# A change to a kernel

A Trainium2 kernel in raw Bass. Each change is traced through the code before it is run; then its result is given, and at the end why.

## The inputs

From the reference program:

~~~python
D_MODEL = 1024
BATCH = 1
SEQ = 256
DEPTH = 2
SGU_CHUNK = 128
SGU_GROUPS = 4
SGU_WIDTH = 512
SGU_GROUP_W = SGU_WIDTH // SGU_GROUPS
SSM_WIDTH = 512
SSM_GROUP = 16
SSM_GROUPS = SSM_WIDTH // SSM_GROUP
SSM_STATE = 64
DT_MIN = 0.001
DT_MAX = 0.1
ATT_HEADS = 8
HEAD_DIM = 64
ATT_WIDTH = ATT_HEADS * HEAD_DIM
MOBA_BLOCK = 256
MOBA_TOPK = 3
Q_CHUNK = 128
N_BRANCH = 3
IN_COLS = 2 * SGU_WIDTH + SSM_WIDTH + 3 * ATT_WIDTH + N_BRANCH * D_MODEL
D_FF = -(-8 * D_MODEL // (3 * 256)) * 256
DN_ALPHA = (2 * DEPTH) ** 0.25
DN_BETA = (8 * DEPTH) ** -0.25
LN_EPS = 1e-5
NEG_INF = -1e30
DEPTH_2 = 1
CTX_LEN = 256
GRID_W = 64
H_M = 8
D_HM = 64
W_M = H_M * D_HM
H_R = 8
D_HR = 64
W_R = H_R * D_HR
MIX_W = W_M + W_R
W_LORA = 64
A_LORA = 64
G_LORA = 128
CONV_K = 3
CONV_CH = 2 * W_M + 3 * W_R
SECTION_WIDTHS = (W_M, W_M, W_R, W_R, W_R, W_M, W_M, 4 * H_M, W_LORA, W_LORA, A_LORA, G_LORA)
IN_COLS_2 = sum(SECTION_WIDTHS)
CHUNK = 64
N_GROUPS = 4
E_PER_GROUP = 8
def setup_inputs(seed=0):
    out = dict(first_inputs(seed))
    for name, value in second_inputs(seed + 1).items():
        if name != "x":
            out[name + "_2"] = value
    return out
def setup_inputs(seed=0):
    import zlib
    import numpy as np
    out = dict(_drawn_inputs(seed))
    spreads = {}
    factors = {'sgu_ln_g': 5.478,
     'sgu_ln_b': 7.02,
     'sgu_b': 4.491,
     'ssm_lambda_re': 64.0,
     'ssm_lambda_im': 28.896,
     'ssm_log_dt': 27.24,
     'ssm_b_re': 37.44,
     'ssm_b_im': 35.856,
     'ssm_c_re': 23.56,
     'ssm_c_im': 30.296,
     'glu_b': 25.149,
     'm_bias_i_2': 3.523,
     'm_norm_w_2': 3.095,
     'r_kk_2': 35.754,
     'r_ka_2': 3.331,
     'r_norm_w_2': 3.056,
     'r_norm_b_2': 14.485,
     'ln2_b_2': 2.823,
     'rt_g_b_2': 4.578,
     'rt_e_b_2': 12.711}
    for name, (base, spread) in spreads.items():
        noise = np.random.default_rng([zlib.crc32(name.encode()), seed]).standard_normal(out[name].shape)
        drawn = base * np.exp(spread * noise) if base else spread * noise
        out[name] = jnp.asarray(drawn.astype(out[name].dtype))
    for name, factor in factors.items():
        out[name] = (out[name] * factor).astype(out[name].dtype)
    return out
~~~

## The kernel

This version passes the check below. Parts that the changes do not touch are left out, as marked.

~~~python
import math
from contextlib import ExitStack
import numpy as np
import concourse.bass as bass
from concourse import mybir
ALU = mybir.AluOpType
ACT = mybir.ActivationFunctionType
AX_X = mybir.AxisListType.X
F32 = mybir.dt.float32
P = 128
D = 1024
DC = D // P
# ... lines 13 to 15 left out
BANK = 512
BANKS = 8
# ... lines 18 to 31 left out
SLOT = 4096
# ... lines 33 to 36 left out
DMAS = {"w13": 2, "pair_in": 2}
PAIR_SLOTS = 4
# ... lines 39 to 46 left out
    keys = [("xT", q) for q in range(4)] + [("vec", 0), ("wT", 0), ("CT", 0), ("CT", 1)]
# ... lines 48 to 83 left out
class Tickets:
    def __init__(self, phases, pick, n, counted=lambda ph, key: 1):
        self.at, base = {}, [0] * n
        for ph in phases:
# ... lines 88 to 98 left out
            base = [x + ph.times * y for x, y in zip(base, per)]
    def value(self, key, it, ago=0):
# ... lines 101 to 103 left out
class Chain:
    def __init__(self, sem, base=0, it=0, per=0):
        self.sem, self.base, self.it, self.per, self.n = sem, base, it, per, 0
    def count(self):
        self.n += 1
        return self.it * self.per + (self.base + self.n)
    def end(self, times=1):
        assert times == 1 or self.per == self.n, f"a run of the body has {self.n} steps"
        return self.base + times * self.n
class Kit:
    def __init__(self, nc, ctx, phases, events):
        self.closes = {g: u for ph in phases for g, u in ph.closes.items()}
        self.banks = Tickets(phases, lambda ph: ph.groups, BANKS)
        self.fills = Tickets(phases, lambda ph: ph.groups, BANKS, lambda ph, key: key not in ph.closes)
        ring = [ph for ph in phases if ph.name != "pairs"]
        pairs = [ph for ph in phases if ph.name == "pairs"]
        self.ring = Tickets(ring, lambda ph: ph.units, SLOTS)
        self.landings = Tickets(ring, lambda ph: ph.units, SLOTS, lambda ph, key: DMAS.get(key[0], 1))
        own = Tickets(pairs, lambda ph: ph.units, PAIR_SLOTS)
        self.ring.at |= {key: (SLOTS + b, first, per) for key, (b, first, per) in own.at.items()}
        own = Tickets(pairs, lambda ph: ph.units, PAIR_SLOTS, lambda ph, key: DMAS.get(key[0], 1))
        self.landings.at |= {key: (SLOTS + b, first, per) for key, (b, first, per) in own.at.items()}
        sem = lambda name: ctx.enter_context(nc.semaphore(name))
        self.bank_filled = [sem(f"bank{b}_filled") for b in range(BANKS)]
        self.bank_drained = [sem(f"bank{b}_drained") for b in range(BANKS)]
        self.slot_landed = [sem(f"slot{s}_landed") for s in range(SLOTS + PAIR_SLOTS)]
        self.slot_used = [sem(f"slot{s}_used") for s in range(SLOTS + PAIR_SLOTS)]
        self.sync_steps, self.tensor_steps = sem("sync_steps"), sem("tensor_steps")
        self.per = dict(events)
        self.sem = {name: sem(name) for name in events}
        self.psum = ctx.enter_context(nc.psum_tensor("psum", [P, BANKS, BANK], F32))
# ... lines 135 to 140 stand in the diff
        if key in self.closes:
            return self.ring.value(self.closes[key], it, ago)[1] + 1
        return self.fills.value(key, it, ago)[1]
    def empty(self, key):
        return self.bank_drained[self.banks.at[key][0]]
    def empty_count(self, key, it=0):
        return self.banks.value(key, it)[1]
    def drained_count(self, key, it=0, ago=0):
        return self.banks.value(key, it, ago)[1] + 1
    def used_up(self, key):
        return self.slot_used[self.ring.at[key][0]]
    def free_count(self, key, it=0):
# ... lines 153 to 155 left out
    def landed_count(self, key, it=0):
# ... lines 157 to 162 left out
    def count(self, name, it=0, n=None):
        unit = 16 if name.startswith("dma_") else 1
        n = self.per[name] if n is None else n
        return it * (self.per[name] * unit) + n * unit
# ... lines 167 to 172 left out
def layer_sync(sp, K, A):
    with sp.Fori(0, DEPTH) as l:
        one = bass.ds(l, 1)
        def par(dst, src, name="dma_params"):
# ... lines 177 to 184 left out
        for nat, src in ((K.b_nat_re, A["ssm_b_re"]), (K.b_nat_im, A["ssm_b_im"])):
# ... lines 186 to 188 left out
        for nat, src in ((K.c_nat_re, A["ssm_c_re"]), (K.c_nat_im, A["ssm_c_im"])):
# ... lines 190 to 199 left out
        src = {"glu_w": A["glu_w"], "w_a": A["w_branch_a"], "w_b": A["w_branch_b"], "w_c": A["w_branch_c"]}
        for kind, c in filter(None, layer_units()):
# ... lines 202 to 211 left out
            elif kind == "w_out":
                if c == 0:
                    sp.wait_ge(K.empty(("y", 3)), K.drained_count(("y", 3), l))
                    sp.sem_inc(K.sync_steps, 1)
                    for i, vec in enumerate((A["ln1_g"], A["ln1_b"], A["ln2_g"], A["ln2_b"])):
                        sp.dma_start(K.ln_rows[:, i, :], vec[one, :].broadcast_to([P, D])).then_inc(K.sem["dma_ln"], 16)
# ... lines 218 to 232 left out
def layer_tensor(pe, K):
# ... lines 234 to 236 left out
    pairs = cols(T)
    with pe.Fori(0, DEPTH) as l:
# ... lines 239 to 277 left out
        bank = K.bank(("vec", 0))
# ... lines 279 to 282 left out
        bank = K.bank(("wT", 0))
# ... lines 284 to 298 left out
        for i, nat in enumerate((K.bbar_re, K.bbar_im)):
            pe.wait_ge(K.empty(("BT", i)), K.empty_count(("BT", i), l))
# ... lines 301 to 303 left out
            ins.then_inc(K.full(("BT", i)), 1)
        project("q", 3)
        def state_inputs(n):
            b, j0 = n // 2, 2 * (n % 2)
            if n == 0:
                for i in range(2):
                    pe.wait_ge(K.empty(("BT", i)), K.drained_count(("BT", i), l))
# ... lines 311 to 434 left out
        banks = {(tt, hf): K.bank(("f2", tt, hf)) for tt in range(TT) for hf in range(2)}
# ... lines 436 to 450 left out
def layer_scalar(act, K):
    with act.Fori(0, DEPTH) as l:
        def drain(key, dst, fn=ACT.Copy, src=lambda bank: bank, **kw):
            act.wait_ge(K.full(key), K.full_count(key, l))
            act.activation(dst, src(K.bank(key)), fn, **kw).then_inc(K.empty(key), 1)
        pairs = lambda bank: bank.rearrange("p (k n) -> p k n", k=2)
        for q in range(4):
            drain(("xT", q), K.xT[:, 2 * q:2 * q + 2, :], src=pairs)
# ... lines 459 to 464 left out
        for i in range(2):
            drain(("ssm", i), K.zssm[:, 2 * i:2 * i + 2, :], src=pairs)
# ... lines 467 to 472 left out
        for i in range(2):
            drain(("u", i), K.uT[:, 2 * i:2 * i + 2, :], ACT.Gelu_apprx_tanh, src=pairs)
        for i, dst in enumerate((K.bT_re, K.bT_im)):
            act.wait_ge(K.full(("BT", i)), K.full_count(("BT", i), l))
# ... lines 477 to 479 left out
            ins.then_inc(K.empty(("BT", i)), 1)
        act.wait_ge(K.sem["v_var"], K.count("v_var", l))
        act.activation(K.v_std, K.v_mv[:, :, 1], ACT.Sqrt).then_inc(K.sem["v_std"], 1)
        for i in range(2):
            drain(("q", i), K.qT[:, 2 * i:2 * i + 2, :], src=pairs)
# ... lines 485 to 492 left out
        K.link_act = Chain(K.act_done, 0, l, ACT_LINKS)
        rotation(0)
        rotation(1)
        for i in range(2):
            drain(("k", i), K.kT[:, 2 * i:2 * i + 2, :], src=pairs)
        for tt in range(TT):
            drain(("av", tt), K.av[:, tt, :])
        for n in range(HEADS):
# ... lines 501 to 508 left out
            for g in GATES_WITH[n]:
                drain(("gate", g), K.gates[:, 2 * g:2 * g + 2, :], ACT.Sigmoid, src=pairs)
# ... lines 511 to 529 left out
        for q in range(4):
            drain(("x1T", q), K.xT[:, 2 * q:2 * q + 2, :], src=pairs)
# ... lines 532 to 538 left out
def layer_gpsimd(pool, K):
    with pool.Fori(0, DEPTH) as l:
        link = Chain(K.pool_done, 0, l, POOL_LINKS)
# ... lines 542 to 546 left out
        def angles(n):
# ... lines 548 to 550 left out
            pool.tensor_tensor(out, K.token.unsqueeze(1).broadcast_to([P, 2, T]),
                                    K.sv[:, 3, 2 * n:2 * n + 2].unsqueeze(2).broadcast_to([P, 2, T]), ALU.mult).then_inc(link.sem, 1)
# ... lines 553 to 590 left out
def layer_vector(dve, K):
    with dve.Fori(0, DEPTH) as l:
        link = Chain(K.dve_done, 0, l, 0)
        link.per = K.dve_links
        V, sv = K.vec, K.sv
        tt_op, ts_op = dve.tensor_tensor, dve.tensor_scalar
        dve.wait_ge(K.sem["dma_params"], K.count("dma_params", l))
        dve.tensor_copy(K.vrows[64:64 + ST, :].rearrange("t (g p) -> t g p", g=2),
                                 K.dtrow[64:64 + ST, :].unsqueeze(2).broadcast_to([ST, 2, 64])).then_inc(K.sem["dt_row"], 1)
# ... lines 600 to 663 left out
        def stats(src, mv, st, n):
            for i in range(n):
                dve.bn_stats(st[:, i, :], src[:, i * BANK:(i + 1) * BANK]).then_inc(link.sem, 1)
# ... lines 667 to 669 left out
            dve.bn_aggr(mv, st[:, 0:n, :].rearrange("p a b -> p (a b)")).then_inc(link.sem, 1)
# ... lines 671 to 744 left out
        pairs = lambda bank: bank.rearrange("p (k n) -> p k n", k=2)
# ... lines 746 to 764 left out
        def norm(name, key, row, last):
# ... lines 766 to 775 left out
            for tt in range(TT):
# ... lines 777 to 787 left out
                elif tt == TT - 1:
                    ins.then_inc(K.sem[last], 1)
# ... lines 790 to 793 left out
        for c in range(FFN_UNITS):
            dve.wait_ge(K.empty(("f1", c)), K.drained_count(("f1", c), l))
            dve.wait_ge(K.full(("f3", c)), K.full_count(("f3", c), l))
            tt_op(K.hT[:, 2 * c:2 * c + 2, :], pairs(K.silu[:, c % 2, :]), pairs(K.bank(("f3", c))), ALU.mult).then_inc(K.empty(("f3", c)), 1)
        norm("x2", "f2", 2, "x_in")
        link.end(DEPTH)
S_ALL = 2 * T
SB = S_ALL // P
HH = 8
ZS = 2
Z0 = 32
CH = 64
HP = HH // 2
# ... lines 807 to 821 left out
    keys = [("bvec", 0)]
# ... lines 823 to 842 left out
CHUNKS = S_ALL // CH
LAT = T // CH
def wkv_groups():
    keys = []
    for c in range(CHUNKS + 1):
# ... lines 848 to 852 left out
        for z in range(ZS):
            if c < CHUNKS:
                keys += [("t1", c, z), ("t2", c, z)]
            if c > LAT:
                keys += [("y", c - 1, z)]
            if 0 < c < CHUNKS:
                keys += [("st", c - 1, z)]
        if c == CHUNKS:
            break
        for n in range(1, LEVELS + 1):
            for z in range(ZS):
                if n < LEVELS:
                    keys += [("pw", n, c, z)]
                if n > 1:
                    keys += [("iv", n, c, z)]
# ... lines 868 to 874 stand in the diff
    keys = [(k, hp) for k in ("ym", "yv") for hp in range(HP)] + [("g1", i) for i in range(2)]
    keys += [("out2", tt, hf) for hf in range(2) for tt in range(TT)] + [("h2T", q) for q in range(4)]
    keys += [("rt", tt) for tt in range(TT)] + [("h2", tt, hf) for tt in range(TT) for hf in range(2)]
    return keys + [("g2", i) for i in range(2)] + [("pos", tt) for tt in range(TT)]
def tail_closes():
# ... lines 880 to 890 left out
    keys = [("in", 0), ("xg", 0), ("xg", 1), ("hidT", 0), ("in", 1), ("down", 0), ("hidT", 1), ("putT", 0), ("down", 1)]
# ... lines 892 to 951 left out
def mid_tensor(pe, K):
    ident = K.ident
    def product(out, pairs_, last=None):
        for i, (a, b) in enumerate(pairs_):
            ins = pe.matmul(out, a, b, start=i == 0, stop=i == len(pairs_) - 1)
        if last:
            ins.then_inc(K.full(last), 1)
# ... lines 959 to 962 left out
    bank = K.bank(("bvec", 0))
# ... lines 964 to 1004 left out
    bank = K.bank(("lw", 0))
    product(bank, [(w[:, kc, 32:160], K.hsT[:, kc, :]) for kc in range(DC)], ("lw", 0))
    pe.wait_ge(K.empty(("la", 0)), K.empty_count(("la", 0)))
    bank = K.bank(("la", 0))
    product(bank[0:64, :], [(w[:, kc, 160:224], K.hsT[:, kc, :]) for kc in range(DC)], ("la", 0))
    pe.wait_ge(K.empty(("lg", 0)), K.empty_count(("lg", 0)))
    bank = K.bank(("lg", 0))
# ... lines 1012 to 1034 left out
        bank = K.bank(("al", c))
# ... lines 1036 to 1045 left out
        bank = K.bank(("gl", i))
# ... lines 1047 to 1055 left out
        bank = K.bank(("ss", c))
# ... lines 1057 to 1062 left out
        bank = K.bank(("mv", i))
# ... lines 1064 to 1068 left out
        bank = K.bank(("bs", i))
# ... lines 1070 to 1072 left out
    bank = K.bank(("gT", 0))
    n = Z0 + HH
    for i in range(SB):
        ins = pe.transpose(bank[:, i * n:(i + 1) * n], K.g_row[0:n, i * P:(i + 1) * P], ident[0:n, 0:n])
# ... lines 1077 to 1084 left out
        bank = K.bank(("bG", h))
# ... lines 1086 to 1099 left out
        bank = K.bank(("em", hp))
# ... lines 1101 to 1125 left out
        bank = K.bank((mean, hp))
# ... lines 1127 to 1130 left out
        bank = K.bank((var, hp))
# ... lines 1132 to 1137 left out
def mid_scalar(act, K):
    link = Chain(K.act_done, K.act_base)
    def drain(key, dst, fn=ACT.Copy, n=BANK, parts=slice(None), src=lambda b: b, **kw):
# ... lines 1141 to 1169 left out
        ins = act.activation(K.row_t[r, :], K.row_t[r, :], ACT.Ln, bias=1.0)
# ... lines 1171 to 1174 left out
    def centre(name, i, base, dst, n):
        act.wait_ge(K.full((name, i)), K.full_count((name, i)))
        bank = K.bank((name, i))
        if n == 1:
            act.activation(dst[:, i, :], bank, ACT.Copy, scale=K.taps[:, 4, base + i:base + i + 1]).then_inc(K.sem[name + "_center"], 1)
            return
        for j in range(2):
            c = 2 * i + j
            act.activation(dst[:, c, :], bank[:, j * T:(j + 1) * T], ACT.Copy,
                                    scale=K.taps[:, 4, base + c:base + c + 1]).then_inc(K.sem[name + "_center"], 1)
# ... lines 1185 to 1216 left out
    for h in range(HH):
        for z in range(ZS):
            n = 2 * h + z
            act.wait_ge(K.sem["expo_in"], K.count("expo_in", 0, n + 1))
            act.activation(K.st[:, h % 2, z, :, :], K.st[:, h % 2, z, :, :], ACT.Exp).then_inc(K.sem["expo"], 1)
# ... lines 1222 to 1237 left out
def mid_gpsimd(pool, K):
    link = Chain(K.pool_done, K.pool_base)
# ... lines 1240 to 1255 left out
        at = 0 if z == 0 else CH - 1
# ... lines 1257 to 1260 left out
    for z in range(ZS):
        pool.tensor_copy(K.pick[:, z], K.ident[:, Z0 * z:Z0 * z + HH].unsqueeze(2).broadcast_to([P, HH, P])).then_inc(link.sem, 1)
        pool.wait_ge(link.sem, link.count())
    pool.sem_inc(K.sem["pick"], 1)
    for h in range(HH):
        for z in range(ZS):
            n = 2 * h + z
            pool.wait_ge(K.sem["expo"], K.count("expo", 0, n + 1))
            st = K.st[:, h % 2, z, SB // 2:, :]
# ... lines 1270 to 1272 left out
    K.pool_base = link.base + link.n
def mid_vector(dve, K):
    link = Chain(K.dve_done, K.dve_base)
    tt_op, ts_op, stt = dve.tensor_tensor, dve.tensor_scalar, dve.scalar_tensor_tensor
# ... lines 1277 to 1285 left out
    bank = K.bank(("bvec", 0))
# ... lines 1287 to 1305 left out
        bank = K.bank(("mod", m))
# ... lines 1307 to 1313 left out
        ins = dve.tensor_copy(K.gate_w[:, :, Z0 * k:Z0 * k + HH], w[:, :, lo:lo + HH])
    ins.then_inc(K.sem["gate_w"], 1)
    dve.wait_ge(K.full(("lif", 0)), K.full_count(("lif", 0)))
    bank = K.bank(("lif", 0))
# ... lines 1318 to 1320 left out
        ins = ts_op(K.lf_row[r, :], bank[f, :], K.bias_f[f, :], None, ALU.add)
# ... lines 1322 to 1345 left out
        ins = tt_op(K.neg_m[r, :], K.neg_G[r, :], b[r, T:], ALU.subtract)
# ... lines 1347 to 1351 left out
    def conv(name, key, dst, c, base, lat_only):
        dve.wait_ge(K.full(key), K.full_count(key))
        bank = K.bank(key)
# ... lines 1355 to 1358 left out
        last = None
        for dy, dx in conv_taps():
            w = K.taps[:, 3 * (dy + 1) + dx + 1, base + c:base + c + 1]
            for ctx in ((False,) if lat_only or dy else (False, True)):
                if last is not None:
                    last.then_inc(link.sem, 1)
# ... lines 1365 to 1371 left out
                last = stt(out=o, in0=i, scalar=w, in1=o, op0=ALU.mult, op1=ALU.add)
# ... lines 1373 to 1396 left out
    for c in range(4):
        last = conv("rr", ("rr", c // 2), K.r_T, c, 8, True)
        if c % 2 == 0:
            last.then_inc(link.sem, 1)
            dve.wait_ge(link.sem, link.count())
        else:
            last.then_inc(K.empty(("rr", c // 2)), 1)
# ... lines 1404 to 1410 left out
    for c in range(4):
        last = conv("mk", ("mk", c), K.km, c, 4, False)
        last.then_inc(K.empty(("mk", c)), 1)
# ... lines 1414 to 1427 left out
    for c in range(4):
        last = conv("mq", ("mq", c // 2), K.qm, c, 0, True)
        if c % 2 == 0:
            last.then_inc(link.sem, 1)
            dve.wait_ge(link.sem, link.count())
        else:
            last.then_inc(K.empty(("mq", c // 2)), 1)
# ... lines 1435 to 1438 left out
        bank = K.bank(("bs", i)).rearrange("p (k n) -> p k n", k=2)
# ... lines 1440 to 1446 left out
        bank = K.bank(("bG", h))
# ... lines 1448 to 1490 left out
        ins = tt_op(K.mixed[:, hp, :], K.mixed[:, hp, :], K.mixed_gate[:, hp, :], ALU.mult)
# ... lines 1492 to 1496 left out
    K.dve_base = link.base + link.n
def head_norm_vector(dve, K, link, mean, var, centred, v, std, src, eps):
# ... lines 1499 to 1510 left out
    for hp in range(HP - 2, HP):
# ... lines 1512 to 1517 left out
    dve.wait_ge(link.sem, link.count())
def chunk_at(c, z):
    first = (c // LAT) * T
    return first + (c % LAT) * CH if z == 0 else first + T - CH - (c % LAT) * CH
def turn_of(c, z):
# ... lines 1523 to 1540 stand in the diff
            pe.wait_ge(K.empty(key), K.drained_count(key))
    def inner(c, z):
        t, lat = K.wkv[z], c >= LAT
        pe.wait_ge(K.sem["hats"], turn_of(c, z))
        kr = t.decayed(c, lat)
        each(("mr", c, z), 2 if lat else 1, (t.b, kr))
        each(("m", c, z), 1, (t.decayed(c, False)[:, :, 0, :], t.b))
        each(("nr", c, z), 2 if lat else 1, (t.k, kr))
    def turned(c, z):
# ... lines 1550 to 1564 stand in the diff
        z_now, zt_now = now[:, :, 0, :], now[:, :, 1, :]
        if n == 1:
            drained(("mr", c, z), ("m", c, z))
        else:
            drained(("pw", n - 1, c, z))
# ... lines 1570 to 1589 stand in the diff
        each(("nv", c, z), 1, (t.nk[:, :, 0, :], t.own(c, VT)))
    def solved(c, z):
        t = K.wkv[z]
        drained(("iv", LEVELS, c, z), ("nv", c, z))
        each(("wu", c, z), 2, (t.inv, t.own(c, KRT, 2)))
    def moved(c, z):
        t = K.wkv[z]
        drained(("wu", c, z), ("t1", c, z))
        if c == CHUNKS - 1:
            each(("gr", c, z), 1, (t.wu[:, :, 0, :], t.own(c, RB)))
        elif c >= LAT:
            each(("gr", c, z), 2, (t.wu[:, :, 0, :], t.own(c, RB, 2)))
        else:
            each(("gr", c, z), 1, (t.wu[:, :, 0, :], t.own(c, BT)))
    def outputs(c, z):
        t = K.wkv[z]
        u0, vt = t.wu[:, :, 1, :], t.own(c, VT)
        if c > 0:
            drained(("gr", c, z), ("st", c - 1, z))
# ... lines 1609 to 1620 stand in the diff
                inner(c, z)
            if c > 1:
                moved(c - 1, z)
        for z in range(ZS):
            if c < CHUNKS:
                turned(c, z)
            if c > 0:
                outputs(c - 1, z)
        if c == CHUNKS:
# ... lines 1630 to 1638 left out
def wkv_scalar(act, K):
    def decay(c, z):
        t = K.wkv[z]
        if c > 0:
            act.wait_ge(K.full(("t2", c - 1, z)), K.full_count(("t2", c - 1, z)))
        if c > 1:
            act.wait_ge(K.empty(("st", c - 2, z)), K.drained_count(("st", c - 2, z)))
        at = chunk_at(c, z)
        cum = K.cum[:, z, :, at:at + CH]
        one = 1 if z == 0 else 0
        act.activation(t.p[:, c % 2, :, one:one + CH], cum, ACT.Exp, scale=-DECAY_SCALE)
        act.activation(t.p_inv, cum, ACT.Exp, scale=DECAY_SCALE).then_inc(K.sem["decay"], 1)
    def copy(key, dst, src):
        act.wait_ge(K.full(key), K.full_count(key))
        act.activation(dst, src, ACT.Copy).then_inc(K.empty(key), 1)
    act.wait_ge(K.sem["wkv_tiles"], K.count("wkv_tiles"))
    for z in range(ZS):
        decay(0, z)
# ... lines 1657 to 1681 stand in the diff
        p = t.p[:, c % 2]
        before, upto = (p[:, :, 0:CH], p[:, :, 1:CH + 1]) if z == 0 else (p[:, :, 1:CH + 1], p[:, :, 0:CH])
        kr = t.decayed(c, True)
        tt_op(kr[:, :, 0, :], K.kh[:, :, at:at + CH], before, ALU.mult)
        if c >= LAT:
            tt_op(kr[:, :, 1, :], K.r_T[:, :, at - T:at - T + CH], upto, ALU.mult)
        tt_op(t.kb, K.k_and_a[:, :, :, at:at + CH], t.p_inv.unsqueeze(1).broadcast_to([P, 2, HP, CH]), ALU.mult).then_inc(K.sem["hats"], 1)
    def inner(c, z):
        t, lat = K.wkv[z], c >= LAT
# ... lines 1691 to 1700 stand in the diff
        t, lat = K.wkv[z], c >= LAT
# ... lines 1702 to 1708 stand in the diff
        if c == CHUNKS - 1:
            out, add, n = t.gr[:, :, 0:1, :], t.r_and_one(c)[:, :, 0:1, :], 1
        elif c >= LAT:
# ... lines 1712 to 1735 stand in the diff
            dve.wait_ge(K.sem["inv_start"], turn_of(c, z))
# ... lines 1737 to 1754 stand in the diff
        if c == CHUNKS:
            break
        for n in range(2, LEVELS + 1):
            for z in range(ZS):
# ... lines 1759 to 1764 stand in the diff
    pool.wait_ge(link.sem, link.count())
    pool.affine_select(out=K.earlier, in_=K.earlier, compare_op=ALU.is_gt, fill=0.0, base=0, pattern=[[1, P]],
                       channel_multiplier=-1).then_inc(link.sem, 1)
    pool.wait_ge(link.sem, link.count())
    pool.memset(K.masks.rearrange("p z n t -> p (z n t)"), 1.0).then_inc(link.sem, 1)
    pool.wait_ge(link.sem, link.count())
    pool.memset(K.one, 0.0).then_inc(link.sem, 1)
    pool.wait_ge(link.sem, link.count())
    for r in HEAD_ROWS:
        for z in range(ZS):
            sign = 1 if z == 0 else -1
            for n, compare in enumerate((ALU.is_gt, ALU.is_ge)):
                m = K.masks[r, z, n, :]
                pool.affine_select(out=m, in_=m, compare_op=compare, fill=0.0, base=0, pattern=[[sign, CH]],
# ... lines 1779 to 1783 left out
    pool.iota(K.rank, pattern=[[-1, EXPERTS]], base=EXPERTS, channel_multiplier=0, allow_small_or_imprecise_dtypes=True).then_inc(link.sem, 1)
    pool.wait_ge(link.sem, link.count())
    pool.wait_ge(K.sem["h_m_done"], K.count("h_m_done"))
    for t in K.wkv:
        pool.tensor_copy(t.kr[:, :, 4, :], K.one.unsqueeze(1).broadcast_to([P, HP, CH])).then_inc(link.sem, 1)
# ... lines 1789 to 1791 left out
    K.pool_base = link.base + link.n
# ... lines 1793 to 1807 left out
        src = A["w_ada_2"] if kind == "ada" else A["w_out_2"]
# ... lines 1809 to 1811 left out
def tail_tensor(pe, K):
# ... lines 1813 to 1836 left out
        bank = K.bank(("h2T", q)).rearrange("p (k n) -> p k n", k=2)
# ... lines 1838 to 1845 left out
    for tt in range(TT):
        pe.wait_ge(K.empty(("rt", tt)), K.empty_count(("rt", tt)))
        bank = K.bank(("rt", tt))
# ... lines 1849 to 1851 left out
        pe.matmul(out, K.ones[0:1, :], K.rt_bias[0:1, :], start=False, stop=True).then_inc(K.full(("rt", tt)), 1)
# ... lines 1853 to 1866 left out
        ins = pe.matmul(out, K.earlier, K.chosen[:, tt, :], start=tt == 0, stop=True)
# ... lines 1868 to 1872 left out
def tail_scalar(act, K):
# ... lines 1874 to 1882 left out
        bank = K.bank(("h2T", q))
# ... lines 1884 to 1892 left out
    for tt in range(TT):
        for hf in range(2):
# ... lines 1895 to 1897 left out
            act.activation(half, bank, ACT.Copy).then_inc(K.empty(("h2", tt, hf)), 1)
# ... lines 1899 to 1908 left out
        ins = dve.tensor_tensor(x, x, K.ln2_rows[:, row + 1, :], ALU.add)
# ... lines 1910 to 1921 left out
def tail_vector(dve, K):
    link = Chain(K.dve_done, K.dve_base)
    tt_op, ts_op, stt = dve.tensor_tensor, dve.tensor_scalar, dve.scalar_tensor_tensor
    col = lambda name, i=0, n=1: K.vec2[:, VROWS[name][0] + i:VROWS[name][0] + i + n]
    for z in range(ZS):
        dve.wait_ge(K.empty(("y", CHUNKS - 1, z)), K.drained_count(("y", CHUNKS - 1, z)))
    dve.sem_inc(K.sem["y_ready"], 4)
    dve.tensor_copy(K.c_rows, K.c_col[:, :, 0:1].broadcast_to([P, DC, P])).then_inc(K.sem["c_rows"], 1)
# ... lines 1930 to 1971 left out
    K.dve_base = link.base + link.n
def route(dve, K, link, tt):
    tt_op, ts_op, stt = dve.tensor_tensor, dve.tensor_scalar, dve.scalar_tensor_tensor
    dve.wait_ge(K.full(("rt", tt)), K.full_count(("rt", tt)))
    bank = K.bank(("rt", tt))
# ... lines 1977 to 1999 left out
    tt_op(eight(le), eight(le), t[:, G:2 * G].unsqueeze(2).broadcast_to([P, G, PER_GROUP]), ALU.add).then_inc(link.sem, 1)
# ... lines 2001 to 2020 left out
def plan(dve, K, link):
    tt_op, ts_op, stt = dve.tensor_tensor, dve.tensor_scalar, dve.scalar_tensor_tensor
# ... lines 2023 to 2031 left out
    dve.tensor_tensor_scan(ends, K.ones[:, 0:EXPERTS], blocks, 0.0, ALU.mult, ALU.add).then_inc(link.sem, 1)
# ... lines 2033 to 2047 left out
    for tt in range(TT):
# ... lines 2049 to 2051 left out
        for k in range(TOP):
            tt_op(t, K.chosen[:, tt, :], K.rt_hot[:, tt, 1 + k, :], ALU.mult).then_inc(link.sem, 1)
            dve.wait_ge(link.sem, link.count())
            dve.tensor_reduce(K.place[:, tt, k:k + 1], t, AX_X, ALU.add).then_inc(link.sem, 1)
# ... lines 2056 to 2143 left out
def pair_scalar(act, K):
    blocks = block_count(act, K)
    for q in range(2):
        act.wait_ge(K.full(("first", q)), K.full_count(("first", q)))
        act.activation(K.xg[:, 4 * q:4 * q + 4, :], by_pair(K.bank(("first", q))), ACT.Copy).then_inc(K.empty(("first", q)), 1)
    with act.Fori(0, PAIRS) as i, act.If(i * 2 < blocks):
# ... lines 2150 to 2153 left out
        def hidden_turned(j):
            act.wait_ge(K.full(("hidT", j)), K.full_count(("hidT", j), i))
            bank = K.bank(("hidT", j))[:, 0:EC * PLACES].rearrange("p (k n) -> p k n", k=EC)
            act.activation(K.p_hidT[:, j], bank, ACT.Copy).then_inc(K.empty(("hidT", j)), 1)
        def out_low(j):
            act.wait_ge(K.full(("down", j)), K.full_count(("down", j), i))
            act.activation(K.p_out[j * PLACES:(j + 1) * PLACES, 0, :], K.bank(("down", j))[0:PLACES, :], ACT.Copy).then_inc(
# ... lines 2161 to 2164 left out
        for q in range(2):
            act.wait_ge(K.full(("xg", q)), K.full_count(("xg", q), i))
            act.activation(K.xg[:, 4 * q:4 * q + 4, :], by_pair(K.bank(("xg", q))), ACT.Copy).then_inc(K.empty(("xg", q)), 1)
# ... lines 2168 to 2170 left out
        act.activation(K.put_T.rearrange("p a b -> p (a b)"), K.bank(("putT", 0))[:, 0:T], ACT.Copy).then_inc(K.empty(("putT", 0)), 1)
# ... lines 2172 to 2175 left out
        ins = dve.tensor_scalar(K.hit[:, tt, 0, :], slots, K.place[:, tt, 0:1], None, ALU.is_equal)
# ... lines 2177 to 2179 left out
        ins = dve.scalar_tensor_tensor(out=K.chosen_at[:, tt, :], in0=slots, scalar=K.place[:, tt, 1:2], in1=K.hit[:, tt, 0, :],
                                       op0=ALU.is_equal, op1=ALU.add)
# ... lines 2182 to 2191 left out
        ins = dve.tensor_tensor(K.weight_at[:, tt, :], K.hit[:, tt, 1, :], K.hit[:, tt, 2, :], ALU.add)
    ins.then_inc(K.sem["weighted"], 1)
PLACE_LINKS, FIRST_LINKS = 4, 2
def pair_vector(dve, K):
    blocks = block_count(dve, K)
    link = Chain(K.place_done)
# ... lines 2198 to 2202 left out
    with dve.Fori(0, PAIRS) as i, dve.If(i * 2 < blocks):
        link = Chain(K.place_done, FIRST_LINKS, i, PLACE_LINKS)
# ... lines 2205 to 2222 left out
        dve.tensor_scalar(K.place, K.place, 2.0 * PLACES, None, ALU.subtract).then_inc(link.sem, 1)
# ... lines 2224 to 2235 left out
    link = Chain(K.dve_done, K.dve_base)
# ... lines 2237 to 2257 left out
        self.sbuf, self.size, self.at, self.top = sbuf, size, 0, 0
# ... lines 2259 to 2270 left out
    K.x_tok, K.xT = tile(TT, D), tile(DC, T)
    K.uT, K.v_ln, K.zssm, K.y_g, K.oT, K.av = (tile(WC, T) for _ in range(6))
    K.v_ln = K.v_ln.rearrange("p a b -> p (a b)").rearrange("p (a b) -> p a b", a=TT)
    K.av = K.av.rearrange("p a b -> p (a b)").rearrange("p (a b) -> p a b", a=TT)
    at = tile.at
    K.qT, K.kT = tile(WC, T), tile(WC, T)
    tile.at = at
    K.merged = tile(DC, T)
    at = tile.at
    K.hT = tile(FC, T)
    tile.at = at
    K.gates = tile(3 * DC, T)
    K.bT_re, K.bT_im = tile(4, BANK), tile(4, BANK)
    K.cT_re, K.cT_im = tile(WC, P), tile(WC, P)
    K.b_nat_re, K.b_nat_im = tile(ST, 32), tile(ST, 32)
    K.c_nat_re, K.c_nat_im = tile(WC, P), tile(WC, P)
    K.w_nat, K.wT = tile(WC, P), tile(WC, P)
    K.vrows, K.vec, K.dtrow, K.sgu_bias = tile(P), tile(P), tile(2), tile(W5)
    K.v_gain, K.v_bias = (K.oT.rearrange("p a b -> p (a b)")[:, i * W5:(i + 1) * W5] for i in range(2))
    K.sv, K.decay = tile(11, ST), tile(ST)
    K.v_mv, K.v_std, K.x_mv, K.x_std, K.bn = tile(TT, 2), tile(TT), tile(TT, 2), tile(TT), tile(2, 6)
    K.score, K.prob, K.probT = tile(2, 3 * P), tile(2, 3 * P), tile(2, 3 * P)
# ... lines 2293 to 2303 left out
class Wkv:
# ... lines 2305 to 2314 left out
    def powers(self, n):
        return self.x[:, :, 2 * (n % 2):2 * (n % 2) + 2, :]
    def own(self, c, i, n=1):
        at = 5 + 6 * (c % 2) + i
        return self.x[:, :, at, :] if n == 1 else self.x[:, :, at:at + n, :]
    def strict_out(self, c, lat):
        return self.x[:, :, 0:6 + 6 * (c % 2):5 + 6 * (c % 2), :] if lat else self.x[:, :, 0:1, :]
    def pairs_out(self, c, lat):
        return self.nk[:, :, 0:2 + c % 2:1 + c % 2, :] if lat else self.nk[:, :, 0:1, :]
# ... lines 2324 to 2328 left out
RB, BT, KT, VT, KRT, NV = range(6)
# ... lines 2330 to 2333 left out
def second_tiles(K, tile):
# ... lines 2335 to 2393 left out
    own = [tile(SLOT) for _ in range(2)]
# ... lines 2395 to 2400 left out
def constants(pool, K):
# ... lines 2402 to 2407 left out
    pool.iota(K.token, pattern=[[1, T]], base=0, channel_multiplier=0, allow_small_or_imprecise_dtypes=True).then_inc(link.sem, 1)
    pool.wait_ge(link.sem, link.count())
    for lo, n, base in ((0, P, 0), (P, T, -P)):
        part = K.distance[:, lo:lo + n]
        pool.iota(part, pattern=[[1, n]], base=base, channel_multiplier=-1, allow_small_or_imprecise_dtypes=True).then_inc(link.sem, 1)
# ... lines 2413 to 2426 left out
def program(nc, A, out):
# ... lines 2428 to 2433 left out
    with ExitStack() as ctx:
        sem = lambda name: ctx.enter_context(nc.semaphore(name))
        K = Kit(nc, ctx, phases, LAYER_EVENTS | MID_EVENTS | CHUNK_EVENTS | TAIL_EVENTS | PAIR_EVENTS)
        K.setup_done, K.dve_done, K.act_done, K.pool_done = map(sem, ("setup_done", "dve_done", "act_done", "pool_done"))
# ... lines 2438 to 2509 left out
~~~

## The check

Each version is built for the chip and then run in the instruction-level simulator with its race detector on. The run must end, and the outputs must be finite and agree with the reference within bounds. A version can fail by a data race, a semaphore race, a deadlock, NaN or inf, wrong values, a read of memory that it has not written, or a refusal by the build. The simulator fills memory that was never written with NaN and refuses most reads of bytes that still belong to an earlier tile.

## Change 1, to the kernel above

~~~diff
--- before.py
+++ after.py
@@ -135,6 +135,10 @@
         self.slot = ctx.enter_context(nc.sbuf_tensor("ring", [P, SLOTS, SLOT], F32))
     def bank(self, key):
         return self.psum[:, self.banks.at[key][0], :]
+    def two_banks(self, key):
+        b = self.banks.at[key][0]
+        assert b % 2 == 0
+        return self.psum[:, b:b + 2, :]
     def full(self, key):
         return self.used_up(self.closes[key]) if key in self.closes else self.bank_filled[self.banks.at[key][0]]
     def full_count(self, key, it=0, ago=0):
@@ -868,7 +872,7 @@
             if n == 1:
                 keys += [("nv", c, z) for z in range(ZS)]
         keys += [("wu", c, z) for z in range(ZS)]
-    return keys
+    return [key for key in keys for key in (key, None)]
 def tail_units():
     return [("ada", 4), ("ada", 5), ("wo2", 0), ("wo2", 1), ("ada", 10), ("ada", 11)]
 def tail_groups():
@@ -1523,18 +1527,45 @@
     return c * ZS + z + 1
 def by_pair(bank, n=P):
     return bank[:, 0:HP * n].rearrange("p (u n) -> p u n", u=HP)
-def by_two(bank, n=2):
-    return bank[:, 0:HP * n * CH].rearrange("p (u n t) -> p u n t", u=HP, n=n)
+def by_head(banks, n=CH):
+    return banks.rearrange("p b (u n) -> p (b u) n", u=2)[:, :, 0:n]
+def by_two(banks, n=2):
+    return by_head(banks, n * CH).rearrange("p u (n t) -> p u n t", n=n)
+def apart(banks):
+    return banks.rearrange("p b (u n) -> p b u n", u=2)[:, :, :, 2 * CH:3 * CH]
 HEAD_ROWS = [slice(h * HD, (h + 1) * HD) for h in range(2)]
+CROSSED = HP // 2
+def quadrants(us=range(CROSSED)):
+    for u in us:
+        for h in range(2):
+            yield u, HEAD_ROWS[h], HEAD_ROWS[1 - h]
+        for h in range(2):
+            yield u + CROSSED, HEAD_ROWS[h], HEAD_ROWS[h]
+def halves(us=range(HP)):
+    return [(u, r, r) for u in us for r in HEAD_ROWS]
 def wkv_tensor(pe, K):
     one = K.one
+    ones = one.unsqueeze(1).broadcast_to([P, HP, CH])
     def each(key, n, *terms):
         pe.wait_ge(K.empty(key), K.empty_count(key))
-        bank = by_pair(K.bank(key), n * CH)
-        for u in range(HP):
+        bank = by_head(K.two_banks(key), n * CH)
+        for two in range(CROSSED):
             for i, (a, b) in enumerate(terms):
-                for r in HEAD_ROWS:
-                    ins = pe.matmul(bank[r, u, :], a[r, u], b[r, u], start=i == 0, stop=i == len(terms) - 1)
+                for u, r, out in quadrants([two]):
+                    ins = pe.matmul(bank[out, u, :], a[r, u], b[r, u], start=i == 0, stop=i == len(terms) - 1)
+        ins.then_inc(K.full(key), 1)
+    def with_state(key, terms, a, b):
+        pe.wait_ge(K.empty(key), K.empty_count(key))
+        banks = K.two_banks(key)
+        bank, side = by_head(banks, CH), apart(banks)
+        for two in range(CROSSED):
+            for i, (x, y) in enumerate(terms):
+                for u, r, out in quadrants([two]):
+                    place = side[out, 0, u, :] if u < CROSSED else bank[out, u, :]
+                    pe.matmul(place, x[r, u], y[r, u], start=i == 0, stop=u < CROSSED and i == len(terms) - 1)
+            for u, r, out in halves([two + CROSSED, two]):
+                place = side[out, 1, u, :] if u < CROSSED else bank[out, u, :]
+                ins = pe.matmul(place, a[r, u], b[r, u], start=u < CROSSED, stop=True)
         ins.then_inc(K.full(key), 1)
     def drained(*keys):
         for key in keys:
@@ -1550,15 +1581,22 @@
         t = K.wkv[z]
         at = chunk_at(c, z)
         v, kr = K.rv[:, :, at:at + CH], t.decayed(c, False)[:, :, 0, :]
-        for name, two in (("t1", (t.b, t.k)), ("t2", (v, kr))):
-            key = (name, c, z)
-            pe.wait_ge(K.empty(key), K.empty_count(key))
-            bank = by_two(K.bank(key))
-            for i, src in enumerate(two):
-                for u in range(HP):
-                    for r in HEAD_ROWS:
-                        ins = pe.matmul(bank[r, u, i, :], src[r, u, :], one[r, :], start=True, stop=True)
-            ins.then_inc(K.full(key), 1)
+        key = ("t1", c, z)
+        pe.wait_ge(K.empty(key), K.empty_count(key))
+        bank = by_two(K.two_banks(key))
+        for i, src in enumerate((t.b, t.k)):
+            for u, r, out in quadrants():
+                ins = pe.matmul(bank[out, u, i, :], src[r, u, :], one[r, :], start=True, stop=True)
+        ins.then_inc(K.full(key), 1)
+        key = ("t2", c, z)
+        pe.wait_ge(K.empty(key), K.empty_count(key))
+        banks = K.two_banks(key)
+        bank, side = by_two(banks), apart(banks)
+        for u, r, out in quadrants():
+            pe.matmul(side[out, 0, u, :] if u < CROSSED else bank[out, u, 0, :], v[r, u, :], one[r, :], start=True, stop=True)
+        for u, r, out in halves():
+            ins = pe.matmul(side[out, 1, u, :] if u < CROSSED else bank[out, u, 1, :], kr[r, u, :], one[r, :], start=True, stop=True)
+        ins.then_inc(K.full(key), 1)
     def level(n, c, z):
         t = K.wkv[z]
         now = t.powers(n - 1)
@@ -1570,20 +1608,19 @@
         if n < LEVELS:
             key = ("pw", n, c, z)
             pe.wait_ge(K.empty(key), K.empty_count(key))
-            bank = by_two(K.bank(key))
+            bank = by_two(K.two_banks(key))
             for i, (a, b) in enumerate(((zt_now, z_now), (z_now, zt_now))):
                 if i == 0 and n == LEVELS - 1:
                     continue
-                for u in range(HP):
-                    for r in HEAD_ROWS:
-                        ins = pe.matmul(bank[r, u, i, :], a[r, u], b[r, u], start=True, stop=True)
+                for u, r, out in quadrants() if n > 1 else halves():
+                    ins = pe.matmul(bank[out, u, i, :], a[r, u], b[r, u], start=True, stop=True)
             ins.then_inc(K.full(key), 1)
         if n == 2:
             pe.wait_ge(K.sem["inv_start"], turn_of(c, z))
         elif n > 2:
             drained(("iv", n - 1, c, z))
         if n > 1:
-            each(("iv", n, c, z), 1, (zt_now, t.inv))
+            each(("iv", n, c, z), 1, (zt_now, t.inv), (ones, t.inv))
     def values(c, z):
         drained(("nr", c, z), ("t2", c, z))
         t = K.wkv[z]
@@ -1609,12 +1646,13 @@
         else:
             drained(("wu", c, z), ("t1", c, z))
         if c >= LAT:
-            each(("y", c, z), 1, (u0, t.own(c, RB)), (vt, t.nk[:, :, 1 + c % 2, :]), (t.s, t.gr[:, :, 0, :]))
+            with_state(("y", c, z), [(u0, t.own(c, RB)), (vt, t.nk[:, :, 1 + c % 2, :])], t.s, t.gr[:, :, 0, :])
         if c < CHUNKS - 1:
             terms = [(t.own(c, KT), vt), (t.own(c, BT), u0)]
             if c > 0:
-                terms += [(t.gr[:, :, 1, :], t.s)]
-            each(("st", c, z), 1, *terms)
+                with_state(("st", c, z), terms, t.gr[:, :, 1, :], t.s)
+            else:
+                each(("st", c, z), 1, *terms)
     for c in range(CHUNKS + 1):
         for z in range(ZS):
             if c < CHUNKS:
@@ -1657,25 +1695,30 @@
     for c in range(CHUNKS):
         for z in range(ZS):
             t = K.wkv[z]
-            copy(("t1", c, z), t.own(c, BT, 2), by_two(K.bank(("t1", c, z))))
-            copy(("t2", c, z), t.own(c, VT, 2), by_two(K.bank(("t2", c, z))))
+            copy(("t1", c, z), t.own(c, BT, 2), by_two(K.two_banks(("t1", c, z))))
+            key = ("t2", c, z)
+            act.wait_ge(K.full(key), K.full_count(key))
+            act.activation(t.own(c, VT, 2)[:, CROSSED:], by_two(K.two_banks(key))[:, CROSSED:], ACT.Copy)
+            act.activation(t.own(c, VT, 2)[:, 0:CROSSED], apart(K.two_banks(key)).rearrange("p n u t -> p u n t"),
+                           ACT.Copy).then_inc(K.empty(key), 1)
         for n in range(1, LEVELS):
             for z in range(ZS):
                 t, key = K.wkv[z], ("pw", n, c, z)
                 last = slice(1 if n == LEVELS - 1 else 0, 2)
-                copy(key, t.powers(n)[:, :, last, :], by_two(K.bank(key))[:, :, last, :])
+                copy(key, t.powers(n)[:, :, last, :], by_two(K.two_banks(key))[:, :, last, :])
             if n == 1:
                 for z in range(ZS):
                     key = ("nv", c, z)
-                    copy(key, K.wkv[z].own(c, NV), by_pair(K.bank(key), CH))
+                    copy(key, K.wkv[z].own(c, NV), by_head(K.two_banks(key), CH))
             if n in (2, 3) and c < CHUNKS - 1:
                 decay(c + 1, n - 2)
         for z in range(ZS):
             key = ("wu", c, z)
-            copy(key, K.wkv[z].wu, by_two(K.bank(key)))
+            copy(key, K.wkv[z].wu, by_two(K.two_banks(key)))
 def wkv_vector(dve, K):
     tt_op, stt = dve.tensor_tensor, dve.scalar_tensor_tensor
     spread = lambda a: a.unsqueeze(1).broadcast_to([P, HP, *a.shape[1:]])
+    link = Chain(K.dve_done, K.dve_base)
     def hats(c, z):
         t, at = K.wkv[z], chunk_at(c, z)
         dve.wait_ge(K.sem["decay"], turn_of(c, z))
@@ -1691,10 +1734,10 @@
         n = 2 if lat else 1
         key = ("mr", c, z)
         dve.wait_ge(K.full(key), K.full_count(key))
-        tt_op(t.strict_out(c, lat), by_two(K.bank(key), n), spread(K.masks[:, z, 0:n, :]), ALU.mult).then_inc(K.empty(key), 1)
+        tt_op(t.strict_out(c, lat), by_two(K.two_banks(key), n), spread(K.masks[:, z, 0:n, :]), ALU.mult).then_inc(K.empty(key), 1)
         key = ("m", c, z)
         dve.wait_ge(K.full(key), K.full_count(key))
-        tt_op(t.powers(0)[:, :, 1, :], by_pair(K.bank(key), CH), spread(K.masks[:, 1 - z, 0, :]), ALU.mult).then_inc(K.empty(key), 1)
+        tt_op(t.powers(0)[:, :, 1, :], by_head(K.two_banks(key), CH), spread(K.masks[:, 1 - z, 0, :]), ALU.mult).then_inc(K.empty(key), 1)
         dve.wait_ge(K.empty(("mr", c, z)), K.drained_count(("mr", c, z)))
         tt_op(t.inv, t.powers(0)[:, :, 0, :], spread(K.one), ALU.add).then_inc(K.sem["inv_start"], 1)
     def pairs(c, z):
@@ -1702,7 +1745,7 @@
         n = 2 if lat else 1
         key = ("nr", c, z)
         dve.wait_ge(K.full(key), K.full_count(key))
-        tt_op(t.pairs_out(c, lat), by_two(K.bank(key), n), spread(K.masks[:, z, 0:n, :]), ALU.mult).then_inc(K.empty(key), 1)
+        tt_op(t.pairs_out(c, lat), by_two(K.two_banks(key), n), spread(K.masks[:, z, 0:n, :]), ALU.mult).then_inc(K.empty(key), 1)
     def moved(c, z):
         t, key = K.wkv[z], ("gr", c, z)
         dve.wait_ge(K.full(key), K.full_count(key))
@@ -1712,24 +1755,41 @@
             out, add, n = t.gr, t.r_and_one(c), 2
         else:
             out, add, n = t.gr[:, :, 1:2, :], t.kr[:, :, 4:5, :], 1
-        tt_op(out, by_two(K.bank(key), n), add, ALU.add).then_inc(K.empty(key), 1)
+        tt_op(out, by_two(K.two_banks(key), n), add, ALU.add).then_inc(K.empty(key), 1)
     def outputs(c, z):
         t = K.wkv[z]
         if c >= LAT:
             key, at = ("y", c, z), chunk_at(c, z) - T
             dve.wait_ge(K.full(key), K.full_count(key))
-            y = K.y_sum[:, :, at:at + CH]
+            straight, (moved_part, kept_part) = by_head(K.two_banks(key), CH), (apart(K.two_banks(key))[:, n] for n in range(2))
+            y, x = K.y_sum[:, CROSSED:, at:at + CH], K.y_sum[:, 0:CROSSED, at:at + CH]
             if c < LAT + LAT // 2:
-                dve.tensor_copy(y, by_pair(K.bank(key), CH)).then_inc(K.empty(key), 1)
+                dve.tensor_copy(x, moved_part).then_inc(link.sem, 1)
+                dve.tensor_copy(y, straight[:, CROSSED:])
             else:
                 before = ("y", 2 * LAT - 1 - (c - LAT), 1 - z)
                 dve.wait_ge(K.empty(before), K.drained_count(before))
-                tt_op(y, y, by_pair(K.bank(key), CH), ALU.add).then_inc(K.empty(key), 1)
+                tt_op(x, x, moved_part, ALU.add).then_inc(link.sem, 1)
+                tt_op(y, y, straight[:, CROSSED:], ALU.add)
+            dve.wait_ge(link.sem, link.count())
+            tt_op(x, x, kept_part, ALU.add).then_inc(K.empty(key), 1)
         if c < CHUNKS - 1:
             key = ("st", c, z)
             last = t.p[:, c % 2, :, CH:CH + 1] if z == 0 else t.p[:, c % 2, :, 0:1]
+            last = last.broadcast_to([P, HP, CH])
             dve.wait_ge(K.full(key), K.full_count(key))
-            tt_op(t.s, by_pair(K.bank(key), CH), last.broadcast_to([P, HP, CH]), ALU.mult).then_inc(K.empty(key), 1)
+            straight = by_head(K.two_banks(key), CH)
+            if c == 0:
+                tt_op(t.s, straight, last, ALU.mult).then_inc(K.empty(key), 1)
+                return
+            moved_part, kept_part = (apart(K.two_banks(key))[:, n] for n in range(2))
+            s = t.s[:, 0:CROSSED]
+            dve.tensor_copy(s, moved_part).then_inc(link.sem, 1)
+            tt_op(t.s[:, CROSSED:], straight[:, CROSSED:], last[:, CROSSED:], ALU.mult)
+            dve.wait_ge(link.sem, link.count())
+            tt_op(s, s, kept_part, ALU.add).then_inc(link.sem, 1)
+            dve.wait_ge(link.sem, link.count())
+            tt_op(s, s, last[:, 0:CROSSED], ALU.mult).then_inc(K.empty(key), 1)
     def grow(n, c, z):
         t, key = K.wkv[z], ("iv", n, c, z)
         if n == 2:
@@ -1737,18 +1797,16 @@
         else:
             dve.wait_ge(K.empty(("iv", n - 1, c, z)), K.drained_count(("iv", n - 1, c, z)))
         dve.wait_ge(K.full(key), K.full_count(key))
-        tt_op(t.inv, t.inv, by_pair(K.bank(key), CH), ALU.add).then_inc(K.empty(key), 1)
+        dve.tensor_copy(t.inv, by_head(K.two_banks(key), CH)).then_inc(K.empty(key), 1)
     for z in range(ZS):
         hats(0, z)
     for c in range(CHUNKS + 1):
         for z in range(ZS):
             if c < CHUNKS:
                 inner(c, z)
+                pairs(c, z)
             if c > 1:
                 moved(c - 1, z)
-        if c < CHUNKS:
-            for z in range(ZS):
-                pairs(c, z)
         if c > 0:
             for z in range(ZS):
                 outputs(c - 1, z)
@@ -1759,6 +1817,7 @@
                 grow(n, c, z)
             if n in (3, 4) and c < CHUNKS - 1:
                 hats(c + 1, n - 3)
+    K.dve_base = link.base + link.n
 def wkv_tiles_gpsimd(pool, K):
     link = Chain(K.pool_done, K.pool_base)
     pool.memset(K.earlier, 1.0).then_inc(link.sem, 1)
~~~

### Trace

1. The hunks, in order.
- `Kit.two_banks`: a view of banks b and b+1, with b even.
- `wkv_groups`: each key is followed by `None`.
- Helpers: `by_head`, `by_two`, `apart`, `quadrants`, `halves`.
- `wkv_tensor`: `each` writes crossed output rows for u = 0, 1. `with_state` is new. `t1` and `t2` are written out separately. `pw` is straight at n = 1 and crossed after. `iv` gains the term `(ones, t.inv)`. `y` and `st` use `with_state`.
- `wkv_scalar`: drains read two banks, and `t2` takes two activations.
- `wkv_vector`: a `Chain` on `dve_done`, split `y` and `st` drains, `grow` becomes a copy, `pairs` moves beside `inner`, and `K.dve_base` is stored at the end.

2. Geometry. `"p b (u n) -> p (b u) n"` with u=2 gives 256 columns per u. The strides 512 and 256 merge. So u = 0, 1 lie in bank b and u = 2, 3 in bank b+1. With n=2, `by_two` covers columns 0..127 of each u. `apart` covers 128..191 of each u, dims [P, bank, u, 64]. No overlap, and each matmul stays within one bank.

3. Row tiles. The Trainium skill's PSUM page says different row tiles may not write one bank and quadrant at the same time. Crossed matmuls (rows 0:64 to out 64:128, rows 64:128 to out 0:64) all go to bank b. Straight ones go to bank b+1. Each bank × quadrant therefore sees one row tile. In `t2`, `side[out, 0, u]` is bank b, crossed; `side[out, 1, u]` is bank b+1, written by `halves`, straight. `with_state` places them likewise. `pw` at n=1 is straight in both banks, and the wait on `K.empty(key)` separates it from an earlier crossed key. Closed.

4. Does a `start=True` clear an open group? In `each`, for two=0, term 0 starts u=0 (bank b) and u=2 (bank b+1), and later terms accumulate. Two=1 starts only after those groups end. In `with_state`, u=2 is open in bank b+1 while terms run. `halves([2, 0])` first closes u=2 on both row halves with `start=False, stop=True`. Only then does `side[out, 1, 0]` start in the same bank. The clear touches bits, not data, so finished u=2 values remain. Closed.

5. Are the operands of every product in the same row half for u<2? Call 0 the home half and 1 the swapped one. `t.b`, `t.k`, `kr` and `v` are 0.
- `mr`, `m`, `nr`: 1, so RB, `powers(0)`, `nk` and the starting `inv` are 1.
- `t1`: BT and KT are 1. `t2`: VT is 1 (crossed) and KRT is 0 (straight).
- `pw` n=1 uses `halves()`: `powers(1)` is 1. `iv` n=2 pairs `powers(1)`=1 with `inv`=1 and gives 0; `pw` n=2 gives 0. At n=3 both are 0, giving 1; n=4 gives 0, n=5 gives 1, n=6 gives 0.
- The definition of LEVELS is left out. `CH = 64`, with last factor `powers(LEVELS - 1)`, needs power 32, hence LEVELS 6, which ends `inv` at 0.
- `nv`: `nk` 1 with VT 1 gives 0. `wu`: `inv` 0 with KRT 0 and NV 0 gives 1.
- `gr`: `wu` 1 with RB, BT 1 gives 0, matching the home-half `r_and_one` and `kr` slot 4.
- `y` and `st` terms: 1 with 1 gives 0. State products: `gr` 0 with `t.s` 0, straight, give 0. At c=0 `st` has no state and is all in its home half.
The masks are filled for both `HEAD_ROWS`, so swapping is harmless. All agree.

6. `iv` arithmetic: `zt_now`·`inv` plus identity·`inv` replaces the former vector add, and `grow` copies. `ones` is `K.one`, already read by `t1`. Same value.

7. Slots. If a `None` takes a position and no count, keys fall on banks 0, 2, 4, 6, each reused every fourth key. The body of `Tickets` (88 to 98) is left out. `filter(None, layer_units())` shows that `None` padding is already used for units, and the same class serves `ph.units` and `ph.groups`. Whether the phase starts on an even bank is in unseen lines; nothing printed shows otherwise.

8. Deadlock over four slots? A middle chunk has the key order mr0 m0 nr0 gr0 mr1 m1 nr1 gr1 (the first part is left out; this is the issue order in `wkv_tensor`), t1 t2 y st for z=0 then z=1, pw1 ×2, nv ×2, the levels, wu ×2. `nr1` needs `nr0` drained. DVE now runs `inner(c,0)`, `pairs(c,0)`, `moved(c-1,0)` before `inner(c,1)`, so it drains `nr0` in time. With the old order DVE would wait on mr1, m1 and gr1 before draining nr0, and gr1 follows the blocked nr1. `t1_0, t2_0, y0, st0` wait on mr1, m1, nr1, gr1, all drained by then. `t1_1, t2_1, y1, st1` wait on the z=0 four: ACT drains the first two, DVE the rest. `nv0` and `nv1` wait on y1 and st1. `pw2_0` and `iv2_0` wait on pw1_0 and pw1_1, and `pw2_1, iv2_1` on nv0, nv1. The next chunk's mr0, m0, nr0, gr0 wait on iv6_0, iv6_1, wu0, wu1. No cycle. `hats(c+1)` at n=3 waits on a `decay` issued after ACT's pw2 copies, which need nothing later from DVE.

9. Does the earlier `pairs` overwrite live `nk`? `pairs_out(c, lat)` writes 0 and 1 for even c, 0 and 2 for odd. Pending `y` of c-1 reads `1 + (c-1) % 2`, the other slot. Slot 0 was last read by `nv` of c-1, before `nr` of c on PE, whose matmuls complete in order. `powers(0)` is overwritten by ACT after pw2; PE's `values` first waits for the nr drain, which DVE issues after the `inv` add. Closed.

10. The chain. `mid_vector` stores `K.dve_base = link.base + link.n`, which `Chain(K.dve_done, K.dve_base)` takes. `y` has one inc and one `count`; `st` with c>0 has two and two. The closing store hands the total to `tail_vector`. In `y`, `tensor_copy(x, moved_part)` is waited for before `tt_op(x, x, kept_part...)`. In `st`, copy, add and multiply on `s` are each separated by a wait. The unsignalled straight write touches other u, and the later increment on VectorE's FIFO follows it. Each vector instruction has at most one PSUM tensor input, as the Trainium skill's PSUM page requires.

11. `t2` drain: the first activation carries no increment; the second on ScalarE's strict FIFO does. Sources [P,2,2,64] match `own(c, VT, 2)` halves: index 0 is v, index 1 is kr. Every column read was written. `pw` at the last level skips index 0, and ACT copies only `slice(1, 2)`.

12. Odd banks carry no count of their own. Entry: PE first waits for `hats`, which DVE issues after `mid_vector` and after ACT's `decay`, hence behind both engines' earlier mid drains. Exit: tail starts its sums behind `y_ready`, after both last `y` drains. The tail's first keys use bank 0 before 1 if issued in key order. Those tail lines are left out.

13. Weighing: placement, accumulation, row halves, slot order and chain counts all close. The riskiest new access is `side[out, 1, u]` with `start=True` in bank b+1, closed by the order `halves([two + CROSSED, two])`. What remains is the unseen `Tickets` body and the odd-bank boundaries. The forecast is that the version passes.

Verdict before the run: it passes the check (chance of passing: 77 in 100).

### Result

The version passed the check. It also gave the right result on a Trainium2 chip.

## Why change 1 passed

A near version deadlocked:

~~~text
DeadlockException: Deadlock detected!
simulate(): machine quiescent with 60 timeline(s) still parked — deadlock:
  core 0 I-11825: parked on SemWait { wait: SyncWait { sync_type: semaphore, id: 102, ant_name: Some("bank2_filled"), wait_mode: sem_ge_imm, wait_value: Some(59), wait_reg: None }, receive_overhead_ns: 7 }
  core 0 I-12756: parked on SemWait { wait: SyncWait { sync_type: semaphore, id: 96, ant_name: Some("barrier_Pool_Activation_PE_DVE_SP_gather"), wait_mode: sem_ge_imm, wait_value: Some(4), wait_reg: None }, receive_overhead_ns: 8 }
[cut]
~~~

From that version to this one:

~~~diff
--- before.py
+++ after.py
@@ -1805,9 +1805,7 @@
             if c < CHUNKS:
                 inner(c, z)
+                pairs(c, z)
             if c > 1:
                 moved(c - 1, z)
-        if c < CHUNKS:
-            for z in range(ZS):
-                pairs(c, z)
         if c > 0:
             for z in range(ZS):
~~~

The riskiest place is bank reuse. `two_banks` gives each key two banks, and the `None` after each key in `wkv_groups` likely reserves the odd one (the `Tickets` body is left out). That leaves four double slots in place of eight single banks.

For 1 < c < CHUNKS the tensor engine issues `mr`, `m`, `nr`, `gr` for z=0 and then for z=1, so the `nr` of z=1 reuses the slot of the `nr` of z=0 and waits for its drain. `pairs(c, z)` does that drain, and it now stands directly after `inner(c, z)`. The vector engine therefore reaches it before it waits for the z=1 `mr`, `m` and `gr`.

The near version kept the `pairs` loop after both `moved(c - 1, z)` calls. There the vector engine waits in `moved` for the z=1 `gr`, which the tensor engine issues behind the z=1 `nr`, and that `nr` waits for `pairs`. This is a cycle. The message shows a parked wait on `bank2_filled` at 59; it is likely such a vector wait, since the message names neither engine nor key.

The kernel before the change kept the late `pairs` safely, because with eight single slots the two `nr` keys fell on different banks. The rule, that a slot's next key waits for its drain, comes from the code.

The trace in hindsight. The forecast was right. Step 8 decided it: it named the four slots, the z=1 `nr` waiting for the z=0 `nr`, and the cycle that the old `pairs` order would make, which is what the near version's run bears out. Step 7 (what `None` does in `Tickets`) and step 12 (the phase's edges, the tail's first keys) rested on left-out lines. In step 5 LEVELS was inferred as 6, and step 8 took the first part of the key order from the issue order. Step 8 traced a middle chunk only. The pass settles for these inputs that the even-bank assert holds, that the swapped halves return home and that the boundaries cause no failure.

To carry over. When a change halves the number of PSUM slots in a rotating allocation, recompute which keys share a slot, and check that each consumer drains the earlier key before it waits for anything the producer issues behind the later one.
